# A change to a kernel

A Trainium2 kernel in raw Bass. Each change is traced through the code before it is run; then its result is given, and at the end why.

## The inputs

From the reference program:

~~~python
D_MODEL = 2048
BATCH = 1
SEQ = 256
DEPTH = 2
N_MIXERS = 3
EPS = 1e-6
Q_BLOCK = 128
MLSTM_HEADS = 8
MLSTM_DV = D_MODEL // MLSTM_HEADS
MLSTM_DQK = MLSTM_DV // 2
MLSTM_CHUNK = 128
MLSTM_CONV = 3
MLSTM_QK_CH = 2 * MLSTM_HEADS * MLSTM_DQK
MLSTM_COLS = MLSTM_QK_CH + 2 * MLSTM_HEADS * MLSTM_DV + 4 * MLSTM_HEADS
MLA_HEADS = D_MODEL // 128
MLA_NOPE = 128
MLA_ROPE = 64
MLA_DV = 128
MLA_KV_RANK = 512
ROPE_BASE = 10000.0
MLA_COLS = MLA_HEADS * (MLA_NOPE + MLA_ROPE) + MLA_KV_RANK + MLA_ROPE
DIL_GROUPS = ((128, 1), (512, 4), (2048, 16))
DIL_HEADS = D_MODEL // 256
DIL_DH = 128
DIL_COLS = len(DIL_GROUPS) * 3 * DIL_HEADS * DIL_DH
N_EXPERTS = 16
N_GROUPS = 4
EXPERTS_PER_GROUP = N_EXPERTS // N_GROUPS
TOP_K = 2
D_EXPERT = D_MODEL // 4
kernel_name = "hybrid_mlstm_mla_dilated_moe_encoder"
~~~

The reference program's inputs, by name, type and shape:

~~~text
x: float32 [1, 256, 2048]
norm_mix: float32 [2, 2048]
norm_ffn: float32 [2, 2048]
a_w_in: float32 [1, 2048, 6176]
a_conv_w: float32 [1, 3, 2048]
a_gate_b: float32 [1, 32]
a_out_norm: float32 [1, 2048]
a_w_out: float32 [1, 2048, 2048]
b_w_in: float32 [1, 2048, 3648]
b_kv_norm: float32 [1, 512]
b_w_ukv: float32 [1, 512, 4096]
b_q_norm: float32 [1, 192]
b_k_norm: float32 [1, 192]
b_w_out: float32 [1, 2048, 2048]
c_w_in: float32 [0, 2048, 9216]
c_q_norm: float32 [0, 3, 128]
c_k_norm: float32 [0, 3, 128]
c_w_out: float32 [0, 1024, 2048]
router_w: float32 [2048, 16]
router_b: float32 [16]
moe_w_gate: float32 [2, 16, 2048, 512]
moe_w_up: float32 [2, 16, 2048, 512]
moe_w_down: float32 [2, 16, 512, 2048]
~~~

## The kernel

This version passes the check below. Parts that the changes do not touch are left out, as marked.

~~~python
import concourse.bass as bass
from concourse import mybir
from contextlib import ExitStack
P = 128
D = 2048
SEQ = 256
NT = SEQ // P
DC = D // P
EPS = 1e-6
UNIT_K = 4
UNIT_C = 512
RING = 8
# ... lines 13 to 27 left out
N_EXP = 16
# ... lines 29 to 32 left out
PAIRS = N_EXP // 2
SLOTS = 64
EXTRA = SEQ // SLOTS - 1
OVER_PAIRS = EXTRA * (N_EXP // 2)
PAIR_UNITS = 24
LAYER_PAIRS = PAIRS + OVER_PAIRS
LAYER_GATHERS = LAYER_PAIRS + 1
MIDDLE = PAIRS - 2
C_ID = 0
C_TRI = 128
C_ONE = 256
C_IOTA = 384
C_MASK = 640
C_LT = 896
C_COS = 912
C_SIN = C_COS + 2 * ROPE
C_ALL = C_SIN + 2 * ROPE
MASKED = 1e30
TINY = 1.1754944e-38
V_MIX = 0
V_FFN = 32
V_CONV = 64
V_KV = 112
V_ROWS = 116
V_OUT = 116
V_ALL = 132
U_QK = 0
U_V = U_QK + 16
U_O = U_V + 16
# ... lines 62 to 67 stand in the diff
U_BOUT = U_PAIRS + 5 * (HEADS_B // 2)
# ... lines 69 to 89 stand in the diff
        slots.append(s)
        turns.append(held[s])
    return slots, turns
PLACE, TURN = places()
S_CKV = U_MOE0
S_PAIRS = S_CKV + 4
S_BOUT = S_PAIRS + 5 * (HEADS_B // 2)
S_ALL = S_BOUT + 16
ROW = 40
NORMS = ("n0", "n2")
TURNS = ("h", "n2")
N2_BANKS = (0, 4, 6, 2)
OVER_PE = (("gathered", 4 * OVER_PAIRS + 4), ("a_turned", OVER_PAIRS), ("sel_turned", OVER_PAIRS), ("y_done", 3 * OVER_PAIRS),
           ("scattered", 8 * OVER_PAIRS))
OVER_ACT = (("sig", OVER_PAIRS), ("at_ready", OVER_PAIRS), ("y_ready", 4 * OVER_PAIRS))
OVER_DVE = (("sel_ready", OVER_PAIRS + 1), ("xg_ready", 4 * OVER_PAIRS + 4), ("a_ready", 2 * OVER_PAIRS),
            ("sct_ready", OVER_PAIRS), ("x_added", 8 * OVER_PAIRS), ("y_low", 4 * OVER_PAIRS))
def pair_turn(l, i):
    return LAYER_PAIRS * l + i + (OVER_PAIRS if i >= MIDDLE else 0)
def gather_turn(l, i):
    return LAYER_GATHERS * l + i + (OVER_PAIRS + 1 if i >= MIDDLE else 0)
OUT_BANKS = (((6, 7), (0, 1), (2, 3), (0, 1)), ((6, 7), (4, 5), (1, 3), (0, 2)))
HEAD_ORDER = ((0, 0), (0, 1), (0, 2), (1, 0), (1, 1), (1, 2), (0, 3), (1, 3),
              (2, 0), (2, 1), (2, 2), (2, 3), (3, 0), (3, 1), (3, 2), (3, 3))
OUT_ORDER = ((0, 0), (0, 1), (0, 2), (1, 0), (1, 1), (1, 2), (2, 0), (2, 1),
             (0, 3), (1, 3), (2, 2), (2, 3), (3, 0), (3, 1), (3, 2), (3, 3))
N_PAIR = HEADS_B // 2
class Chain:
    def __init__(self, eng, sem, base=0):
        self.eng, self.sem, self.base, self.n = eng, sem, base, 0
    def __call__(self, ins):
        self.n += 1
        ins.then_inc(self.sem, 1)
        self.eng.wait_ge(self.sem, self.base + self.n)
def trunk(nc, w, out):
# ... lines 125 to 131 left out
    with ctx:
# ... lines 133 to 135 left out
        def sem(name):
            if name not in sems:
                sems[name] = ctx.enter_context(nc.semaphore(name))
            return sems[name]
# ... lines 140 to 142 left out
        def at(name, offset, shape, dt=f32):
            return nc.alloc_sbuf_tensor_at(name, shape, dt, offset=offset)
        def sb(name, shape, dt=f32):
# ... lines 146 to 150 left out
            return at(name, offset, shape, dt)
        X = sb("X", [P, NT, D])
# ... lines 153 to 156 left out
        HI = [sb(f"HI{s}", [P, UNIT_K, UNIT_C], f32r) for s in range(2)]
        OV = [at(f"OV{s}", over_at + s * UNIT_K * UNIT_C * 4, [P, UNIT_K, UNIT_C]) for s in range(4)]
        OVER_DOUBLE = [at(f"OVD{s}", over_at + 2 * s * UNIT_K * UNIT_C * 4, [P, 2, UNIT_K, UNIT_C]) for s in range(2)]
        WIDE_DOUBLE = at("WIDED", over_at - 2 * UNIT_K * UNIT_C * 4, [P, 2, UNIT_K, UNIT_C])
        DOUBLE = {}
        ring, LO = [], []
        for s in range(RING):
            here = top[0]
            if s % 2 == 0:
                DOUBLE[s] = at(f"DOUBLE{s}", here, [P, 2, UNIT_K, UNIT_C])
            ring.append(sb(f"ring{s}", [P, UNIT_K, UNIT_C]))
            LO.append(at(f"LO{s}", here, [P, UNIT_K, UNIT_C], f32r))
        DOUBLE[RING + 2], DOUBLE[RING + 4], DOUBLE[RING + 6] = OVER_DOUBLE[1], WIDE_DOUBLE, OVER_DOUBLE[0]
        CON = sb("CON", [P, C_ALL])
# ... lines 171 to 183 left out
        SSB = sb("SSB", [P, NT, D // UNIT_C])
        TRI_R, ONE_R = (sb(f"{n}_R", [P, P], f32r) for n in ("TRI", "ONE"))
        PS = ctx.enter_context(nc.psum_tensor("PS", [P, 8, 512], f32))
        IDENT = CON[:, C_ID:C_ID + P]
        TRI = CON[:, C_TRI:C_TRI + P]
        ONES = CON[:, C_ONE:C_ONE + P]
        AREA_W = 13760
        area_at = top[0]
        AREA = sb("AREA", [P, AREA_W])
        WGP = [at(f"WG_{n}", area_at + 4 * a, [P, DC, P], f32r) for n, a in (("hi", 4096), ("lo", 6144))]
        WKRP = [at(f"WKR_{n}", area_at + 4 * a, [P, DC, ROPE], f32r) for n, a in (("hi", 10680), ("lo", 11704))]
        CKH = at("CKH", area_at + 4 * 11704, [P, RC, SEQ], f32r)
        CKL = at("CKL", area_at + 4 * 12728, [P, RC, SEQ], f32r)
        def carve(whole, limit, sizes):
            at_, views = 0, {}
            for name, shape in sizes:
# ... lines 200 to 202 left out
                v = whole[:, at_:at_ + n]
# ... lines 204 to 212 left out
        a_ = carve(AREA, AREA_W, [
            ("QKT", (DC, SEQ)), ("VA", (NT, HEADS_A, VW)), ("R", (SEQ,)), ("COLT", (8, ROW)), ("MP", (8,)),
            ("RSEL", (2, 2 * SEQ)), ("KW", (2, P)), ("CS", (2, VW)), ("Z", (2, SEQ)),
            ("NS", (4, VW)), ("DEN", (8,)), ("DT", (2, SEQ)), ("OGS", (NT, UNIT_C))])
        a_["WG"] = a_["RSEL"][:, 0, :].rearrange("p (c n) -> p c n", c=DC)
        a_["T"] = a_["OGS"]
        HTH = at("HTH", area_at, [P, DC, SEQ], f32r)
        HTL = at("HTL", area_at + 4 * DC * SEQ, [P, NT, HEADS_A // 2, 2 * VW], f32r)
        RS = [at(f"RS_{n}", area_at + 4 * (8808 + SEQ * 2 * n), [P, 2 * SEQ], f32r) for n in range(2)]
        XT0 = at("XT0", over_at, [P, DC, SEQ])
        a_.update(carve(XNF, 2 * D, [
            ("PAD", (2, SEQ + 2)), ("CT", (2, SEQ)), ("SGC", (2, SEQ)), ("LI", (SEQ,)),
            ("LF", (SEQ,)), ("T1", (SEQ,)), ("T2", (SEQ,)), ("B", (SEQ,)), ("RQ", (4, SEQ))]))
        b_ = carve(AREA, 11704, [
            ("OT", (DC, SEQ)), ("KVP", (2 * NT, UNIT_C)), ("QP", (NT, PAIR_Q)), ("QG", (DQ_B,)), ("KG", (DQ_B,)),
            ("KR", (NT, ROPE)), ("KRT", (NT, ROPE)), ("KRR", (NT, ROPE)), ("SS", (8,)), ("RT", (8,)), ("RN", (8,)),
            ("HB", (3072,))])
        b_.update(carve(AREA, DC * SEQ, [("CKV", (NT, RANK)), ("FREE", (DC, ROPE)), ("T", (2, 512)), ("JUNK", (RANK,))]))
        b_["WKR"] = AREA[:, 9656:10680].rearrange("p (c n) -> p c n", c=DC)
        b_["T4"] = AREA[:, 4608:6656].rearrange("p (a b) -> p a b", a=4)
        KRX = AREA[0:ROPE, 7424:7680]
        XNT = XNF.rearrange("p (n a b) -> p n a b", n=8, a=4)
        DIAG = a_["R"].rearrange("p (t c) -> p t c", t=NT)
        SQUARE = a_["QKT"].rearrange("p a b -> p (a b)")[:, 0:D]
        def gate_types(v, y):
            return v.rearrange("p c (y d h) -> p c y d h", y=2, d=2)[:, :, y, :, 0:HEADS_A]
        HB = [XNF[:, 0:3072], b_["HB"]]
        SQ = XNF[:, 3072:4096]
        m_ = carve(AREA, 9104, [
            ("XT", (DC, SEQ)), ("SEL", (2, P)), ("SELG", (2, P)), ("XG", (DC, P)), ("SIG", (F,)), ("A", (F,)),
            ("AT", (FC, P)), ("GP", (NT, 2)), ("GS", (1,)),
            ("SC", (NT, N_EXP)), ("SR", (NT, N_EXP)), ("GATE", (NT, N_EXP)),
# ... lines 245 to 250 stand in the diff
        XTF = (XT0, m_["XT"])
        def head_slots(v, g, cols):
            return v[:, :, :].rearrange("p (y s) n -> p s y n", y=2)[:, 2 * g:2 * g + 2, :, cols]
        def pair_slots(v):
            return v.rearrange("p (s y n) -> p s y n", s=2, y=2)
        rows_ = carve(AREA, AREA_W, [("ROWS", (P,)), ("ROWS2", (P,))])
        ROWS, ROWS2 = rows_["ROWS"], rows_["ROWS2"][0:16, :]
        def hb(p, at, shape):
            n = 1
            for s in shape:
                n *= s
            v = HB[p][:, at:at + n]
            if len(shape) == 2:
                v = v.rearrange("p (a b) -> p a b", a=shape[0])
            if len(shape) == 3:
                v = v.rearrange("p (a b c) -> p a b c", a=shape[0], b=shape[1])
            return v
        QN = [hb(0, 256 * p, (NT, NOPE)) for p in range(2)]
        KN = [hb(0, 512 + 256 * p, (NT, NOPE)) for p in range(2)]
        RQ_, RK_, ROT, ROS = (hb(0, 1024 + 256 * n, (NT, 2, ROPE)) for n in range(4))
        QKN = [hb(0, 2048 + 512 * p, (512,)) for p in range(2)]
        QKR = hb(1, 0, (512,))
        PR = [hb(1, 512 + 512 * p, (2, SEQ)) for p in range(2)]
        PT = [hb(1, 1536 + 512 * p, (2, SEQ)) for p in range(2)]
        def pair_sums(a, g):
            return SMA[:, a, :].rearrange("p (t h) -> p t h", t=NT)[:, :, 2 * g:2 * g + 2]
        def vec(at, n=1):
            return VEC[:, ds(at, n)]
        def vec4(at):
            return VEC[:, at:at + 4].unsqueeze(2).broadcast_to([P, 4, P])
        def ps4(bank):
            return PS[:, bank, :].rearrange("p (a b) -> p a b", a=4)
        def unit_arrived(eng, u):
            eng.wait_ge(sem(f"unit_loaded_{PLACE[u]}"), 16 * TURN[u])
        def flat(v):
            return v[:, :, :].rearrange("p k c -> p (k c)")
        def flat4(v):
            return v[:, :, :, :].rearrange("p h k c -> p (h k c)")
        def in_double(u):
            return DOUBLE[PLACE[u] // 2 * 2][:, PLACE[u] % 2, :, :]
        def gate_rows(layer):
            return (w[n][layer].rearrange("e (q p k) f -> e q p (k f)", p=P, k=2 * UNIT_K)
                    for n in ("moe_w_gate", "moe_w_up"))
        def down_rows(layer):
            return w["moe_w_down"][layer].rearrange("e (c p k) d -> e c p (k d)", p=P, k=2)
        def half(v, k):
            return v[:, UNIT_K * UNIT_C * k:UNIT_K * UNIT_C * (k + 1)]
        def expert_sources(wg, wu, wd, i):
            for q in range(2):
                for m in (wg, wu):
                    for e in range(2):
                        yield m[2 * i + e, q]
            for c in range(2):
                for e in range(2):
                    yield wd[2 * i + e, c]
        def stream(s):
            return s if s < S_CKV else s - S_CKV + U_CKV
        def width(s):
            return PAIR_Q if S_PAIRS <= s < S_BOUT and (s - S_PAIRS) % 5 < 4 else UNIT_C
        block = ctx.enter_context(nc.Block())
        @block.sync
        def _(sp):
# ... lines 313 to 319 stand in the diff
                sp.dma_start(flat(slot) if len(src.shape) == 2 else slot[:, :, 0:src.shape[-1]], src)\
                    .then_inc(sem(f"unit_loaded_{PLACE[u]}"), 16)
            def matrix(base, view, blocks, first_col):
                def body(i):
                    for n in range(8):
                        c = first_col + UNIT_C * (2 * i + n // 4)
                        unit(base + n, view[n % 4][:, :, ds(c, UNIT_C)], i)
                if base == 0:
                    body(0)
                    small_loads()
                    base, first_col, blocks = base + 8, first_col + 2 * UNIT_C, blocks - 2
                if blocks == 2:
                    body(0)
                else:
                    with sp.Fori(0, blocks // 2) as i:
                        body(i)
            def k_view(m):
                return m.rearrange("(q k p) c -> q p k c", p=P, k=UNIT_K)
# ... lines 338 to 375 stand in the diff
                sp.dma_start(CON[:, C_TRI:C_ALL], w["consts"][:, C_TRI:C_ALL]).then_inc(sem("tables_loaded"), 16)
                sp.dma_start(RW[:, :, :], w["router_w"].rearrange("(c p) n -> p c n", p=P)).then_inc(sem("router_loaded"), 16)
                sp.dma_start(RB[:, :], w["router_b"].rearrange("(a n) -> a n", a=1).broadcast_to([P, N_EXP]))\
                    .then_inc(sem("router_loaded"), 16)
                sp.wait_ge(sem("wg_zeroed"), 3)
                for d in range(2):
                    for y in range(2):
                        sp.dma_start(GBC[32 * d:32 * d + HEADS_A, y:y + 1],
                                     w["a_gate_b"][0, (2 * d + y) * HEADS_A:(2 * d + y + 1) * HEADS_A]
                                     .rearrange("(h a) -> h a", a=1)).then_inc(sem("gate_bias"), 16)
            for t in range(NT):
                sp.dma_start(X[:, t, :], w["x"][0, t * P:(t + 1) * P, :]).then_inc(sem(f"x_loaded_{t}"), 16)
            a_in = k_view(w["a_w_in"][0])
            matrix(U_QK, a_in, 4, 0)
            matrix(U_V, a_in, 4, QK_CH)
            matrix(U_O, a_in, 4, QK_CH + D)
            a_out = k_view(w["a_w_out"][0])
            for n, (b, k) in enumerate(HEAD_ORDER):
                unit(U_AOUT + n, a_out[k][:, :, ds(UNIT_C * b, UNIT_C)])
            experts(0, U_MOE0)
# ... lines 396 to 402 stand in the diff
            for i in range(HEADS_B // 2):
                for n in range(4):
                    unit(U_PAIRS + 5 * i + n, b_in[n][:, :, i * PAIR_Q:(i + 1) * PAIR_Q])
                if i == 0:
                    sp.wait_ge(sem("x_final"), 8)
                    sp.dma_start(b_["QG"], w["b_q_norm"].broadcast_to([P, DQ_B])).then_inc(sem("qk_gains"), 16)
                    sp.dma_start(b_["KG"], w["b_k_norm"].broadcast_to([P, DQ_B])).then_inc(sem("qk_gains"), 16)
                unit(U_PAIRS + 5 * i + 4, ukv[:, :, i * UNIT_C:(i + 1) * UNIT_C])
            b_out = k_view(w["b_w_out"][0])
            for n, (b, k) in enumerate(OUT_ORDER):
                unit(U_BOUT + n, b_out[k][:, :, ds(UNIT_C * b, UNIT_C)])
            experts(1, U_MOE1)
            for d in range(4):
                sp.wait_ge(sem("x_final"), 8 + 2 * d + 2)
                cols = slice(UNIT_C * d, UNIT_C * (d + 1))
                sp.dma_start(out.rearrange("b (t p) d -> p (b t) d", p=P)[:, :, cols], X[:, :, cols]).then_inc(sem("stored"), 16)
            sp.wait_ge(sem("stored"), 16 * 4)
        @block.gpsimd
        def _(pool):
            pool.dma_start(VFF[:, :, :].rearrange("p l (q k) -> p l q k", k=2 * UNIT_K),
                           w["norm_ffn"].rearrange("l (q p k) -> p l q k", p=P, k=2 * UNIT_K)).then_inc(sem("gains_loaded"), 16)
            for part in WGP:
                pool.memset(part[:, :, :].bitcast(f32), 0.0).then_inc(sem("wg_zeroed"), 1)
            pool.memset(GBC[:, :], 0.0).then_inc(sem("wg_zeroed"), 1)
            for g in range(4):
# ... lines 428 to 435 left out
            for l in range(2):
# ... lines 437 to 449 left out
                wg, wu = gate_rows(l)
                wd = down_rows(l)
                with pool.If(flag > 0):
                    with pool.Fori(0, EXTRA) as q:
                        with pool.Fori(0, PAIRS) as i:
                            j = q * PAIRS + i
                            whole = list(expert_sources(wg, wu, wd, i))
                            srcs = [half(whole[2 * b + e], k) for b in range(PAIR_UNITS // 4) for k in range(2) for e in range(2)]
                            for n, src in enumerate(srcs):
                                pool.wait_ge(sem(f"over_free_{l}"), j * PAIR_UNITS + n + 1)
                                pool.sem_inc(sem("over_turns"), 1)
                                pool.dma_start(flat(OV[n % 4]), src).then_inc(sem(f"over_loaded_{l}_{n % 4}"), 16)
                    pool.wait_ge(sem(f"over_free_{l}"), 4 + OVER_PAIRS * PAIR_UNITS)
                pool.sem_inc(sem("over_done"), 1)
        @block.tensor
        def _(pe):
            used = sem("unit_used")
            def turn_tokens(v, g, t, bank):
                for k in range(4):
                    c = 4 * g + k
                    last = pe.transpose(PS[:, bank, k * P:(k + 1) * P], v[:, t, c * P:(c + 1) * P], IDENT)
                last.then_inc(sem("turned"), 1)
            def three(out, l, r, first, last):
                pe.matmul(out, l[0], r[0], start=first, stop=False)
                pe.matmul(out, l[0], r[1], start=False, stop=False)
                return pe.matmul(out, l[1], r[0], start=False, stop=last)
            def token_unit(s, banks, lhs, k0, first, last, by_block=False, tokens=None, weights_first=False):
                n = width(s)
                high, low = HI[s % 2], LO[PLACE[stream(s)]]
# ... lines 479 to 484 left out
                for blocks in ([0], [1]) if by_block else ([0, 1],):
                    for p, (part, weights, what) in enumerate(passes):
# ... lines 487 to 490 left out
                        for kk in range(UNIT_K):
                            for t in blocks:
                                mm = pe.matmul(PS[:, banks[t], 0:n], lhs(k0 + kk, t)[part], weights[:, kk, 0:n],
                                               start=first and kk == 0 and p == 0, stop=last and kk == UNIT_K - 1 and p == 2)
                    if by_block and blocks == [0]:
                        mm.then_inc(sem("first_block"), 1)
                mm.then_inc(used, 1)
# ... lines 498 to 504 left out
            def router_side(l, free, before):
                def turn(b):
                    for t in range(NT):
                        pe.wait_ge(sem(free), before + 2 * b + t + 1)
                        for k in range(4):
                            c = 4 * b + k
                            last = pe.transpose(PS[:, 4 + t, k * P:(k + 1) * P], X[:, t, c * P:(c + 1) * P], IDENT)
                        last.then_inc(sem("x_turned"), 1)
                def logits(b):
# ... lines 514 to 519 left out
                return turn, logits
# ... lines 521 to 526 left out
            for n in range(8):
# ... lines 528 to 532 left out
                for k in range(4):
                    c = 4 * g + k
                    last = pe.transpose(PS[:, n, k * P:(k + 1) * P], X[:, t, c * P:(c + 1) * P], IDENT)
                last.then_inc(sem("x0_turned"), 1)
            def spread_roots():
                pe.wait_ge(sem("tables_loaded"), 16)
                pe.wait_ge(sem("diag_ready"), 1)
                for t in range(NT):
                    last = pe.matmul(PS[:, 7, t * P:(t + 1) * P], ONES, DIAG[:, t, :], start=True, stop=True)
                last.then_inc(sem("roots_spread"), 1)
            for b in range(4):
                for n in range(4):
# ... lines 545 to 550 left out
                    for p, (weights, tokens) in enumerate(((HI[u % 2], XTH), (HI[u % 2], XTL), (LO[PLACE[u]], XTH))):
# ... lines 552 to 556 left out
                        for ch in range(4):
                            if b >= 2 and n == 0 and p == 0:
                                pe.wait_ge(sem("qk_free"), 4 * (b - 2) + ch + 1)
                            for kk in range(UNIT_K):
                                k = UNIT_K * n + kk
                                last = pe.matmul(PS[:, 4 * (b % 2) + ch, 0:SEQ], weights[:, kk, ch * P:(ch + 1) * P],
                                                 tokens[:, k, :], start=k == 0 and p == 0, stop=k == DC - 1 and p == 2)
                    last.then_inc(used, 1)
                    if b == 0 and n == 2:
                        spread_roots()
            def v_block(b):
# ... lines 568 to 571 left out
                for n in range(4):
                    token_unit(U_V + 4 * b + n, (2 * (b % 2), 2 * (b % 2) + 1), XTP, UNIT_K * n, n == 0, n == 3)
# ... lines 574 to 590 left out
            for h in range(HEADS_A):
                def o_unit(n):
# ... lines 593 to 596 left out
                    token_unit(u, (6, 7), XTP, UNIT_K * q, q == 0, q == 3)
# ... lines 598 to 607 left out
                else:
                    pe.wait_ge(sem("v_free"), 2 * (D // UNIT_C))
# ... lines 610 to 640 left out
            def head_unit(k):
                b, n = HEAD_ORDER[k]
                token_unit(U_AOUT + k, OUT_BANKS[0][b], HTP, UNIT_K * n, n == 0, n == 3, k == 15, chunks("h", n))
            turn, logits = router_side(0, "aout_free", 0)
            pe.wait_ge(sem("router_loaded"), 32)
            pe.wait_ge(sem("o_free"), 2 + HEADS_A)
            for k in range(3):
                head_unit(k)
            pe.wait_ge(sem("intra_ready"), 4 * HEADS_A)
            pe.wait_ge(sem("inter_read"), HEADS_A)
            for t in range(NT):
                pe.wait_ge(sem("xn_ready"), 7 + t)
                turn_tokens(XN, 3, t, 2 + t)
            for k in range(3, 8):
                head_unit(k)
            turn(0)
            pe.wait_ge(sem("xt_tmp"), 8)
            head_unit(8)
            logits(0)
            turn(1)
            head_unit(9)
            logits(1)
            head_unit(10)
            head_unit(11)
            pe.wait_ge(sem("aout_free"), 4)
            head_unit(12)
            turn(2)
            head_unit(13)
            logits(2)
            head_unit(14)
# ... lines 671 to 677 stand in the diff
                pe.matmul(PS[:, 1, N_EXP:2 * N_EXP], TRI_R[:, :], MK[:, 1, :], start=False, stop=True)\
                    .then_inc(sem("positions"), 1)
                pe.matmul(PS[:, 5, 0:N_EXP], ONE_R[:, :], MK[:, 0, :], start=True, stop=False)
                pe.matmul(PS[:, 5, 0:N_EXP], ONE_R[:, :], MK[:, 1, :], start=False, stop=True)\
                    .then_inc(sem("counts"), 1)
            def turn_final(g):
                for t in range(NT):
                    pe.wait_ge(sem("x_final"), 2 * g + t + 1)
                    turn_tokens(X, g, t, N2_BANKS[g] + t)
            def experts(l, base):
                def order(n):
                    return n // 4 * 4 + 2 * (n % 2) + n // 2 % 2
                def gather(m, j, groups=range(4), first=False):
                    pe.wait_ge(sem(m + "sel_ready"), j + 1)
                    for g in groups:
                        bank = 2 + g % 2
                        if first:
                            pe.wait_ge(sem("xn_ffn"), 8 * l + NT * (g + 1))
                        if g >= 2:
                            pe.wait_ge(sem(m + "xg_ready"), 4 * j + g - 1)
                        for k in range(4):
                            c = 4 * g + k
                            for t in range(NT):
                                last = pe.matmul(PS[:, bank, k * P:(k + 1) * P], XN[:, t, c * P:(c + 1) * P],
                                                 m_["SEL"][:, t, :], start=(t == 0), stop=(t == NT - 1))
                        last.then_inc(sem(m + "gathered"), 1)
                def scatter(m, j, d, final=False):
                    pe.wait_ge(sem(m + "y_low"), 4 * j + d + 1)
                    for t in range(NT):
                        if d > 0 and final:
                            pe.wait_ge(sem("x_final"), 8 * l + 2 * d + t - 1)
                        elif d > 0:
                            pe.wait_ge(sem(m + "x_added"), 8 * (j - l) + 2 * d + t - 1)
                        pe.matmul(PS[:, 2 + t, :], SCT[:, t * P:(t + 1) * P], YH[:, d, :], start=True, stop=False)
                        pe.matmul(PS[:, 2 + t, :], SCT[:, t * P:(t + 1) * P], YL[:, d, :], start=False, stop=True)\
# ... lines 713 to 722 stand in the diff
                        if first:
                            gather(m, g, (2 * q, 2 * q + 1), True)
                        for up in range(2):
                            for k in range(2):
                                if first and up == 0:
                                    pe.wait_ge(sem(m + "xg_ready"), 4 * g + 2 * q + k + 1)
                                units = [8 * q + 4 * up + 2 * e + k for e in range(2)]
                                for n in units:
                                    arrived(n)
                                for kk in range(UNIT_K):
                                    c = 8 * q + UNIT_K * k + kk
                                    for e in range(2):
                                        last = pe.matmul(PS[64 * e:64 * e + 64, up, :], m_["XG"][:, c, 64 * e:64 * e + 64],
                                                         slot(units[e])[:, kk, :], start=(c == 0), stop=(c == DC - 1))
                                        if kk == UNIT_K - 1:
                                            finished(last, units[e])
                                if k == 0 and prev and (following or 2 * q + up < 3):
                                    scatter(m, j - 1, 2 * q + up)
                    if following:
                        if prev:
                            pe.wait_ge(sem(m + "x_added"), 8 * (j - l))
                        gather(m, following)
                    elif prev:
                        scatter(m, j - 1, 3)
                    pe.wait_ge(sem(m + "a_ready"), 2 * j + 2)
# ... lines 748 to 757 left out
                    for c in range(FC):
                        units = [16 + 4 * (c // 2) + 2 * e + c % 2 for e in range(2)]
                        for n in units:
                            arrived(n)
                        for d in range(4):
                            if c == 0 and d == 2:
                                pe.wait_ge(sem(m + "sct_ready"), j + 1)
                            for e in range(2):
                                last = pe.matmul(PS[64 * e:64 * e + 64, 4 + d, :], m_["AT"][:, c, 64 * e:64 * e + 64],
                                                 slot(units[e])[:, d, :], start=(c == 0), stop=(c == FC - 1))
                                if d == 3:
                                    finished(last, units[e])
                            if c == FC - 1 and d < 3:
                                last.then_inc(sem(m + "y_done"), 1)
                    if following:
                        pe.wait_ge(sem(m + "xg_ready"), 4 * following + 4)
                m = "m_"
                def overflow():
                    with pe.Fori(0, EXTRA) as q:
                        with pe.Fori(0, PAIRS) as i:
                            k = q * PAIRS + i
                            j, g = k + MIDDLE + LAYER_PAIRS * l, k + MIDDLE + 1 + LAYER_GATHERS * l
                            for d in range(4):
                                scatter(m, j - 1, d)
                            pe.wait_ge(sem(m + "x_added"), 8 * (j - l))
                            gather(m, g)
                            pair(m, j, g, 0, lambda n: pe.wait_ge(sem(f"over_loaded_{l}_{order(n) % 4}"),
                                                                  16 * (PAIR_UNITS // 4) * k + 16 * (order(n) // 4 + 1)),
                                 lambda n: OV[order(n) % 4], sem(f"over_free_{l}"), False, False)
                    gather(m, gather_turn(l, MIDDLE))
# ... lines 788 to 794 stand in the diff
                            overflow()
                        with pe.Else():
                            pe.drain()
                            for name, total in OVER_PE:
                                pe.sem_inc(sem(m + name), total)
                    if i == MIDDLE - 1:
                        flag = pe.value_load(FLAG[0:1, l:l + 1], min_val=0, max_val=1)
                    last_one = i == PAIRS - 1
                    ahead = 0 if last_one else LAYER_GATHERS * l + i + 1 if i < MIDDLE else gather_turn(l, i + 1)
                    pair(m, pair_turn(l, i), gather_turn(l, i), ahead, arrived, lambda n: in_double(u0 + n), used, True,
                         i > 0, i == 0)
                for d in range(4):
                    scatter(m, pair_turn(l, PAIRS - 1), d, True)
                    if l == 0 and d in (1, 2):
                        turn_final(d - 1)
            route(0)
            experts(0, U_MOE0)
            for n in range(4):
                token_unit(S_CKV + n, (0, 1), XTP, UNIT_K * n, n == 0, n == 3, False, chunks("n2", n), True)
                if n < 2:
                    turn_final(n + 2)
            pe.wait_ge(sem("few_lo"), 2)
            for k in range(DC):
                last = three(PS[0:ROPE, 4, 0:SEQ], [v[:, k, :] for v in WKRP], (XTH[:, k, :], XTL[:, k, :]),
                             k == 0, k == DC - 1)
            last.then_inc(sem("krope_done"), 1)
            def q_unit(i, n):
                if n == 0 and i:
                    pe.wait_ge(sem("q_read"), 2 * i)
                token_unit(S_PAIRS + 5 * i + n, (6, 7), XTP, UNIT_K * n, n == 0, n == 3)
# ... lines 825 to 828 left out
            def out_unit(k):
                b, n = OUT_ORDER[k]
                token_unit(S_BOUT + k, OUT_BANKS[1][b], XTP, UNIT_K * n, n == 0, n == 3, k == 15, ("ot_hi", "ot_ready", n + 1))
# ... lines 832 to 904 left out
            turn, logits = router_side(1, "bout_free", 0)
# ... lines 906 to 924 left out
            for b in range(3):
                turn(b)
                out_unit(12 + b)
                logits(b)
            out_unit(15)
            turn(3)
            logits(3).then_inc(sem("logits"), 1)
            route(1)
            experts(1, U_MOE1)
        @block.scalar
        def _(act):
# ... lines 936 to 942 left out
            def high(s):
# ... lines 944 to 946 left out
                    act.wait_ge(sem("unit_used"), stream(s - 2) + 1)
                act.activation(HI[s % 2][:, :, 0:n], ring[PLACE[u]][:, :, 0:n], ACT.Copy).then_inc(sem("hi_ready"), 1)
# ... lines 949 to 958 left out
            for t in range(NT):
# ... lines 960 to 962 left out
                act.activation(SQUARE, X[:, t, :], ACT.Square, accum_out=SSQ[:, t:t + 1]).then_inc(sem("squares"), 1)
# ... lines 964 to 984 left out
                act.wait_ge(sem("unit_used"), U_V + 4 * b + 4)
# ... lines 986 to 1042 left out
                    act.wait_ge(sem("unit_used"), u + 2)
# ... lines 1044 to 1054 left out
            high(U_AOUT + 1)
            high(U_AOUT + 2)
            head_roots(3)
            high(U_AOUT + 3)
            high(U_AOUT + 4)
            high_heads(3)
            def squares(l, free, before, b):
                for t in range(NT):
                    act.wait_ge(sem(free), before + 2 * b + t + 1)
                    xs = (slice(None), t, slice(UNIT_C * b, UNIT_C * (b + 1)))
                    act.activation(XN[xs], X[xs], ACT.Square, accum_out=SSB[:, t, b:b + 1])\
# ... lines 1066 to 1072 left out
            for n in range(5, 16):
                high(U_AOUT + n)
# ... lines 1075 to 1085 left out
            def experts(l, base):
                act.wait_ge(sem("logits"), l + 1)
# ... lines 1088 to 1091 left out
                for g in range(4):
                    q, k = g // 2, UNIT_K * (g % 2)
                    for t in range(NT):
                        act.activation(XN[:, t, UNIT_C * g:UNIT_C * (g + 1)].rearrange("p (k j) -> p k j", k=UNIT_K),
                                       X[:, t, :].rearrange("p (q j k) -> p q k j", q=2, k=2 * UNIT_K)[:, q, k:k + UNIT_K, :],
# ... lines 1097 to 1111 left out
                def main(i, j):
                    pair("m_", j, lambda n: act.wait_ge(sem("unit_used"), base + PAIR_UNITS * i + n))
# ... lines 1114 to 1116 left out
                with act.If(flag > 0):
                    with act.Fori(0, EXTRA) as q:
                        with act.Fori(0, PAIRS) as i:
                            k = q * PAIRS + i
                            pair("m_", k + MIDDLE + LAYER_PAIRS * l,
                                 lambda n: act.wait_ge(sem(f"over_free_{l}"), 4 + PAIR_UNITS * k + n))
# ... lines 1123 to 1126 left out
                for i in range(MIDDLE, PAIRS):
                    main(i, pair_turn(l, i))
            experts(0, U_MOE0)
# ... lines 1130 to 1145 left out
            act.wait_ge(sem("unit_used"), U_CKV + 4)
# ... lines 1147 to 1164 left out
                act.wait_ge(sem("unit_used"), U_PAIRS + 5 * i + 4)
# ... lines 1166 to 1171 left out
                act.wait_ge(sem("unit_used"), U_PAIRS + 5 * i + 5)
# ... lines 1173 to 1249 left out
            experts(1, U_MOE1)
        @block.vector
        def _(dve):
# ... lines 1253 to 1258 left out
            def low(s):
                u, n = stream(s), width(s)
                dve.wait_ge(sem("hi_ready"), s + 1)
                tt(LO[PLACE[u]][:, :, 0:n], ring[PLACE[u]][:, :, 0:n], HI[s % 2][:, :, 0:n], ALU.subtract)\
# ... lines 1263 to 1301 left out
                dve.wait_ge(sem("unit_used"), U_QK + 4 * (c // 4) + 4)
# ... lines 1303 to 1347 left out
            def one(v, d, at):
                rows = slice(0, 32) if d == 0 else slice(32, ROW)
                return v[rows, at:at + 1]
# ... lines 1351 to 1361 left out
            for d, at in ((0, P - 1), (1, P)):
                tt(one(MP, d, 0), one(B, d, at), one(R, d, at), ALU.add)
                last = ts(one(MP, d, 1), one(R, d, at), -1.0, None, ALU.mult)
# ... lines 1365 to 1402 left out
            dve.tensor_copy(ONES_R[0:ROW, :], ONES[0:ROW, :])
            dve.tensor_copy(TRI_R[:, :], TRI)
            dve.tensor_copy(ONE_R[:, :], ONES)
            stage(0)
            low(U_O)
            for h in range(HEADS_A):
# ... lines 1409 to 1439 left out
                if h == HEADS_A - 1:
                    low(U_AOUT + 1)
# ... lines 1442 to 1462 left out
            low(U_AOUT + 2)
            scale_heads(3)
            low(U_AOUT + 3)
            heads_turned(3, (2, 3))
            def add(l, free, until, b):
                for t in range(NT):
# ... lines 1469 to 1471 left out
                        dve.wait_ge(sem("unit_used"), until)
                    xs = X[:, t, UNIT_C * b:UNIT_C * (b + 1)]
                    tt(xs, PS[:, OUT_BANKS[l][b][t], :], xs, ALU.add).then_inc(sem(free), 1)
            def columns(l, gain, b):
# ... lines 1476 to 1479 left out
            def rooted(n, out):
                dve.wait_ge(sem("square_parts"), 8 * (n + 1))
                link(red(SSQ[:, 0:2], SSB[:, :, :], AX.X, ALU.add))
# ... lines 1483 to 1485 left out
            def route(l):
# ... lines 1487 to 1499 left out
                link(red(G3, G2.rearrange("p (a i) -> p a i", i=4), AX.X, ALU.add))
                link(stt(G5, G3, 1.5, SR.rearrange("p t e -> p (t e)"), ALU.is_lt, ALU.mult))
                link(red(G6[:, 0:8], G5.rearrange("p (a i) -> p a i", i=4), AX.X, ALU.add))
# ... lines 1503 to 1508 left out
                link(red(G6[:, 8:16], G2[:, 0:32].rearrange("p (a i) -> p a i", i=4), AX.X, ALU.add))
# ... lines 1510 to 1514 left out
                link(red(G5[:, 0:2], GATE, AX.X, ALU.add))
# ... lines 1516 to 1520 left out
            def counted(l):
                G5 = m_["G5"]
                dve.wait_ge(sem("counts"), l + 1)
                link(red(G5[:, 4:5], PS[:, 5, 0:N_EXP], AX.X, ALU.max))
                ts(FLAG[:, l:l + 1], G5[:, 4:5], float(SLOTS), None, ALU.is_gt).then_inc(sem("routed"), 1)
                dve.wait_ge(sem("routed"), l + 1)
            def experts(l):
                SEL, SELG, KEY, GATE = m_["SEL"], m_["SELG"], m_["KEY"], m_["GATE"]
                def chosen(out, i, first):
                    shape = [P, NT, 2, SLOTS]
                    slots = CON[:, ds(C_IOTA + first, SLOTS)].unsqueeze(1).unsqueeze(1).broadcast_to(shape)
                    return tt(out.rearrange("p t (e s) -> p t e s", e=2), slots,
                              KEY[:, :, ds(2 * i, 2)].unsqueeze(3).broadcast_to(shape), ALU.is_equal)
                def select(m, i, first):
                    chosen(SEL, i, first).then_inc(sem(m + "sel_ready"), 1)
                def select_again(m, j, i, first):
                    chosen(SELG, i, first)
                    dve.tensor_copy(m_["GP"], GATE[:, :, ds(2 * i, 2)])
                def add_block(m, j, d, counted):
                    for t in range(NT):
                        dve.wait_ge(sem(m + "scattered"), 8 * j + 2 * d + t + 1)
                        xs = X[:, t, d * UNIT_C:(d + 1) * UNIT_C]
# ... lines 1543 to 1552 left out
                def pair(m, j, following, ahead, products, prev, i, first):
                    select_again(m, j, i, first)
                    if following:
                        select(m, i + 1, first)
# ... lines 1557 to 1567 left out
                    elif prev:
# ... lines 1569 to 1578 left out
                base = (U_MOE0, U_MOE1)[l]
# ... lines 1580 to 1583 left out
                def main(i, j, following, ahead, prev):
                    pair(m, j, following, lambda: ahead, lambda n: dve.wait_ge(sem("unit_used"), base + PAIR_UNITS * i + n), prev, i, 0)
# ... lines 1586 to 1589 left out
                with dve.If(flag > 0):
                    dve.drain().then_inc(sem(f"over_free_{l}"), 4)
                    with dve.Fori(0, EXTRA) as q:
                        with dve.Fori(0, PAIRS) as i:
                            k = q * PAIRS + i
# ... lines 1595 to 1599 left out
                            pair(m, j, False, None, lambda n: dve.wait_ge(sem(f"over_free_{l}"), 4 + PAIR_UNITS * k + n), False, i, start)
# ... lines 1601 to 1606 left out
                for i in range(MIDDLE, PAIRS):
                    main(i, pair_turn(l, i), i < PAIRS - 1, gather_turn(l, i + 1), True)
                for d in range(4):
                    add_block(m, pair_turn(l, PAIRS - 1), d, "x_final")
# ... lines 1611 to 1617 left out
            for n in range(4, 8):
                low(U_AOUT + n)
            add(0, "aout_free", U_AOUT + 7, 0)
            low(U_AOUT + 8)
            add(0, "aout_free", U_AOUT + 8, 1)
            columns(0, V_FFN, 0)
            low(U_AOUT + 9)
            columns(0, V_FFN, 1)
            for n in range(10, 14):
                low(U_AOUT + n)
            add(0, "aout_free", U_AOUT + 12, 2)
            low(U_AOUT + 14)
            columns(0, V_FFN, 2)
            low(U_AOUT + 15)
            add(0, "aout_free", U_AOUT + 16, 3)
            columns(0, V_FFN, 3)
# ... lines 1634 to 1653 left out
            for t in range(NT):
                link(tt(b_["JUNK"][:, 0:RANK], CKV[:, t, :], CKV[:, t, :], ALU.mult))
                link(red(SSQ[:, t:t + 1], b_["JUNK"][:, 0:RANK], AX.X, ALU.add))
# ... lines 1657 to 1675 left out
            link(red(MPB[:, 0:2], KRR, AX.X, ALU.add))
# ... lines 1677 to 1681 left out
            def q_sums(i):
# ... lines 1683 to 1685 left out
                link(red(SS[:, 0:4], SQ[:, 0:NT * PAIR_Q].rearrange("p (a c) -> p a c", a=4), AX.X, ALU.add))
            def k_sums(i):
# ... lines 1688 to 1692 left out
                link(red(SS[:, 4:8], SQ[:, 0:4 * NOPE].rearrange("p (a c) -> p a c", a=4), AX.X, ALU.add))
# ... lines 1694 to 1724 left out
            def maxima(i):
                for p in range(2):
                    dve.wait_ge(sem("scores_b"), 2 * i + p + 1)
                    red(SM[:, p, 0:2], PS[:, 2 * p:2 * p + 2, 0:SEQ], AX.X, ALU.max,
# ... lines 1729 to 1770 left out
            columns(1, V_FFN + 16, 0)
            add(1, "bout_free", U_BOUT + 12, 2)
            low(S_BOUT + 13)
            columns(1, V_FFN + 16, 1)
            low(S_BOUT + 14)
            columns(1, V_FFN + 16, 2)
            low(S_BOUT + 15)
            add(1, "bout_free", U_BOUT + 16, 3)
            columns(1, V_FFN + 16, 3)
# ... lines 1780 to 1815 left out
~~~

## The check

Each version is built for the chip and then run in the instruction-level simulator with its race detector on. The run must end, and the outputs must be finite and agree with the reference within bounds. A version can fail by a data race, a semaphore race, a deadlock, NaN or inf, wrong values, a read of memory that it has not written, or a refusal by the build. The simulator fills memory that was never written with NaN and refuses most reads of bytes that still belong to an earlier tile.

## Change 1, to the kernel above

~~~diff
--- before.py
+++ after.py
@@ -62,6 +62,8 @@
 U_AOUT = U_O + 16
 U_MOE0 = U_AOUT + 16
 WIDE = 2 * RING
+ONCE = 2
+EARLY = WIDE + ONCE
 HALVES = 4
 U_CKV = U_MOE0 + PAIRS * PAIR_UNITS
 U_PAIRS = U_CKV + 4
@@ -69,21 +71,30 @@
 U_MOE1 = U_BOUT + 16
 PAIR_Q = 2 * DQ_B
 U_ALL = U_MOE1 + PAIRS * PAIR_UNITS
+FINE = 56
+SINGLES = ({6, 7, 10, 11, *range(EARLY, FINE)}, {6, 7, 10, 11, 12, 13, 16, 17, *range(EARLY, FINE)})
+def in_turn(k):
+    return k // 4 * 4 + (0, 2, 1, 3)[k % 4]
+def before_in_slot(k):
+    return k - EARLY if k < 2 * WIDE else k - WIDE
+def expert(u):
+    return U_MOE0 <= u < U_CKV or u >= U_MOE1
+def split(u):
+    k, singles = (u - U_MOE0, SINGLES[0]) if u < U_CKV else (u - U_MOE1, SINGLES[1])
+    return expert(u) and (k in singles or k >= PAIRS * PAIR_UNITS - HALVES)
 def places():
-    slots, turns, held = [], [], [0] * WIDE
-    def expert(u):
-        return U_MOE0 <= u < U_CKV or u >= U_MOE1
-    def split(u):
-        return any(end - HALVES <= u < end for end in (U_CKV, U_ALL))
+    slots, turns, held = [], [], [0] * EARLY
+    def seat(k):
+        return k if k < WIDE - ONCE else k + ONCE if k < WIDE else (k - ONCE) % WIDE
     for u in range(U_ALL):
         if u < U_MOE0:
             s = u % RING
         elif u < U_CKV:
-            s = (u - U_MOE0) % WIDE
+            s = seat(u - U_MOE0)
         elif u < U_MOE1:
             s = (u - U_CKV) % RING
         else:
-            k = (u - U_MOE1) % WIDE
+            k = seat(u - U_MOE1)
             s = (k + U_MOE1 - U_CKV) % RING if k < RING else k
         if not expert(u) or s % 2 == 0 or split(u):
             held[s] += 1
@@ -245,6 +256,7 @@
             ("KEY", (NT, N_EXP)), ("G1", (NT * 4 * N_EXP,)), ("G2", (NT * 4 * N_EXP,)),
             ("G3", (NT * N_EXP,)), ("G4", (NT * N_EXP,)), ("G5", (NT * N_EXP,)), ("G6", (NT * N_EXP,))])
         DOUBLE[RING] = at(f"DOUBLE{RING}", area_at + 4 * 9664, [P, 2, UNIT_K, UNIT_C])
+        DOUBLE[WIDE] = at(f"DOUBLE{WIDE}", area_at, [P, 2, UNIT_K, UNIT_C])
         YH, YL = (at(f"Y_{n}", area_at + 4 * a, [P, 4, UNIT_C], f32r) for n, a in (("hi", 0), ("lo", 2048)))
         SCT = at("SCT", area_at + 4 * 9392, [P, SEQ], f32r)
         MK = at("MK", area_at + 4 * 9104, [P, NT, N_EXP], f32r)
@@ -313,7 +325,7 @@
             used = sem("unit_used")
             def unit(u, src, i=0):
                 if U_CKV <= u < U_CKV + RING:
-                    sp.wait_ge(used, u - WIDE + 1)
+                    sp.wait_ge(used, U_MOE0 + in_turn(u - U_MOE0 - WIDE + ONCE) + 1)
                 elif u >= RING:
                     sp.wait_ge(used, u - RING + 1 + 8 * i)
                 slot = ring[PLACE[u]]
@@ -338,38 +350,63 @@
             def experts(layer, base):
                 wg, wu = gate_rows(layer)
                 wd = down_rows(layer)
-                def room(u):
-                    if u - base >= WIDE:
-                        sp.wait_ge(used, u - WIDE + 2)
-                    elif u - base < RING:
-                        sp.wait_ge(used, u - RING + 2)
-                    elif u - base > RING:
-                        sp.wait_ge(used, base)
-                        if layer == 0 and u - base == RING + 6:
-                            sp.wait_ge(sem("logits"), 1)
+                def room(k, units):
+                    last = max(in_turn(before_in_slot(k + n)) for n in range(units))
+                    sp.wait_ge(used, base + last + 1)
                 def double(u, src):
-                    room(u)
                     sp.dma_start(flat4(DOUBLE[PLACE[u]]), src).then_inc(sem(f"unit_loaded_{PLACE[u]}"), 16)
+                def single(u, src):
+                    sp.dma_start(in_double(u).rearrange("p k c -> p (k c)"), half(src, u % 2))\
+                        .then_inc(sem(f"unit_loaded_{PLACE[u]}"), 16)
+                first = list(expert_sources(wg, wu, wd, 0))
+                def early(k):
+                    double(base + k, first[k // 2])
+                def early_half(k):
+                    single(base + k, first[k // 2])
                 if layer == 0:
+                    sp.wait_ge(used, U_AOUT)
+                    early(12)
                     sp.wait_ge(sem("xt_ready"), 8)
+                    early(8)
                 else:
                     sp.wait_ge(sem("ot_ready"), 4)
-                double(base + RING, list(expert_sources(wg, wu, wd, 0))[RING // 2])
+                    early(8)
+                for k in (0, 2, 4):
+                    sp.wait_ge(used, base + k - RING + 2)
+                    early(k)
+                if layer:
+                    early_half(12)
+                    early_half(16)
+                sp.wait_ge(used, base - 1)
+                early_half(6)
+                early_half(10)
+                sp.wait_ge(used, base)
+                early_half(7)
+                early_half(11)
+                if layer == 0:
+                    early(14)
+                    sp.wait_ge(sem("logits"), 1)
+                    early(16)
+                else:
+                    early_half(13)
+                    early_half(17)
+                    sp.wait_ge(sem("logits"), 2)
+                    early(14)
+                all_of = [src for i in range(PAIRS) for src in expert_sources(wg, wu, wd, i)]
+                for k in sorted(range(EARLY, FINE), key=lambda k: in_turn(before_in_slot(k))):
+                    room(k, 1)
+                    single(base + k, all_of[k // 2])
                 for i in range(PAIRS):
                     if i == MIDDLE:
                         sp.wait_ge(sem("over_done"), layer + 1)
-                    srcs = list(expert_sources(wg, wu, wd, i))
-                    whole = srcs if i < PAIRS - 1 else srcs[:-HALVES // 2]
-                    for n, src in enumerate(whole):
-                        if i or 2 * n != RING:
-                            double(base + PAIR_UNITS * i + 2 * n, src)
-                u = base + PAIRS * PAIR_UNITS - HALVES
-                for k in range(2):
-                    for e in range(2):
-                        if k == 0:
-                            room(u + 2 * e)
-                        sp.dma_start(DOUBLE[PLACE[u + 2 * e]][:, k, :, :].rearrange("p k c -> p (k c)"), half(srcs[-2 + e], k))\
-                            .then_inc(sem(f"unit_loaded_{PLACE[u + 2 * e + k]}"), 16)
+                    for n in range(PAIR_UNITS // 2):
+                        k = PAIR_UNITS * i + 2 * n
+                        if FINE <= k < PAIRS * PAIR_UNITS - HALVES:
+                            room(k, 2)
+                            double(base + k, all_of[k // 2])
+                for k in sorted(range(PAIRS * PAIR_UNITS - HALVES, PAIRS * PAIR_UNITS), key=in_turn):
+                    room(k, 1)
+                    single(base + k, all_of[k // 2])
             def small_loads():
                 sp.dma_start(a_["WG"], w["a_w_in"][0].rearrange("(c p) n -> p c n", p=P)[:, :, QK_CH + 2 * D:])\
                     .then_inc(sem("wg_loaded"), 16)
@@ -396,7 +433,7 @@
             b_in = k_view(w["b_w_in"][0])
             for n in range(4):
                 unit(U_CKV + n, b_in[n][:, :, Q_COLS:Q_COLS + RANK])
-            sp.wait_ge(used, U_CKV - WIDE + RING + 2)
+            sp.wait_ge(used, U_CKV - WIDE + RING + ONCE + 2)
             sp.dma_start(b_["WKR"], w["b_w_in"][0].rearrange("(c p) n -> p c n", p=P)[:, :, Q_COLS + RANK:])\
                 .then_inc(sem("wkr_loaded"), 16)
             ukv = w["b_w_ukv"][0].rearrange("(k p) c -> p k c", p=P)
@@ -671,7 +708,11 @@
             head_unit(15)
             turn(3)
             logits(3).then_inc(sem("logits"), 1)
+            def keep_on(bank, *columns):
+                for n in columns:
+                    pe.matmul(PS[:, bank, 0:n], ONES, X[:, 0, 0:n], start=True, stop=True)
             def route(l):
+                keep_on(0, 512, 512, 512, 512)
                 pe.wait_ge(sem("mask_ready"), l + 1)
                 pe.matmul(PS[:, 1, 0:N_EXP], TRI_R[:, :], MK[:, 0, :], start=True, stop=True)
                 pe.matmul(PS[:, 1, N_EXP:2 * N_EXP], ONE_R[:, :], MK[:, 0, :], start=True, stop=False)
@@ -713,10 +754,7 @@
                             .then_inc(sem(m + "scattered"), 1)
                 def pair(m, j, g, following, arrived, slot, consumed, whole, prev, first=False):
                     def finished(mm, n):
-                        if not whole:
-                            mm.then_inc(consumed, 1)
-                        elif n % 2:
-                            mm.then_inc(consumed, 2)
+                        mm.then_inc(consumed, 1)
                     if not first:
                         pe.wait_ge(sem(m + "xg_ready"), 4 * g + 4)
                     for q in range(2):
@@ -788,7 +826,7 @@
                 for i in range(PAIRS):
                     u0 = base + PAIR_UNITS * i
                     def arrived(n):
-                        if n % 2 == 0 or (i == PAIRS - 1 and n >= PAIR_UNITS - HALVES):
+                        if n % 2 == 0 or split(u0 + n):
                             unit_arrived(pe, u0 + n)
                     if i == MIDDLE:
                         with pe.If(flag > 0):
~~~

### Trace

1. Hunks in order.
 - Constants and `places()`: ONCE=2, EARLY=18, FINE=56, `SINGLES`, `in_turn`, `before_in_slot`, a new `seat`; 18 slots.
 - `DOUBLE[WIDE]`: a new view at `area_at`, 4096 words.
 - `unit`: the `used` wait for units U_CKV..U_CKV+7.
 - SP `experts`: order, halves and waits of the expert loads.
 - WKR load: wait raised by ONCE.
 - PE `keep_on`: four fp32 matmuls into PSUM bank 0 at the start of `route`.
 - PE `finished`: always adds 1.
 - PE `arrived`: waits for odd units where `split`.

2. Numbers. U_AOUT=48, U_MOE0=64, U_CKV=256, U_PAIRS=260, U_BOUT=300, U_MOE1=316, U_ALL=508; each layer has 192 expert units.
 - `seat`: k=0..13 sit in 0..13; 14, 15 in 16, 17; 16, 17 in 14, 15; 18 in 0; 31 in 13; 32 in 14; 34 in 0; 188..191 in 10..13.
 - `before_in_slot`: 18→0, 31→13, 32→16 (seat 14), 34→18 (seat 0), 56→40 (both seat 6). Every predecessor is the last holder of its slot.
 - The layer 1 remap `(k + U_MOE1 - U_CKV) % RING` gives (k+4)%8 for k<8 and leaves even seats even.

3. Does `used` count in the order `in_turn` assumes? PE runs `units = [8 * q + 4 * up + 2 * e + k for e in range(2)]`, so a group runs 0, 2, 1, 3, and the down loop does the same. With one increment per unit, unit n is counted at `base + in_turn(n) + 1`. The Trainium skill's TensorE page says matmuls complete in program order, so a count names the units done. Totals at multiples of four equal the old totals. The overflow form of `pair` already counted by ones, and its ACT and DVE waits take the same n. Some n arguments are left out.

4. Do load semaphores match TURN? An even unit adds one turn and gets one DMA, either `double` or `single`. An odd unit adds one only if `split`.
 - Layer 0 halves: 6, 7, 10, 11. Whole: 0, 2, 4, 8, 12, 14, 16.
 - Layer 1 halves: 6, 7, 10, 11, 12, 13, 16, 17. Whole: 0, 2, 4, 8, 14.
 - Then 18..55 and 188..191 are halves, 56..186 doubles.
 - These sets equal `SINGLES` plus the last HALVES, and PE waits `if n % 2 == 0 or split(u0 + n)`. Unit 15 sits in slot 17 on the double's semaphore, `unit_loaded_16`, which PE awaits at unit 14, and 14 runs before 15. No load is unawaited and none is awaited twice.

5. Can the SP order deadlock? First trips: k=18 waits base+1, k=20 (before 2) base+2, k=19 base+3, k=21 base+4. The sorted thresholds rise; units 14 and 15 have no successor. A middle trip: k=56 waits for max(40, 42)+1 = base+43, k=58 for base+44. The last are 188, 190, 189, 191 at base+173..176. A load's threshold lies well before the unit itself in PE order, and all loads issued before it have lower thresholds. `over_done` is still awaited before k=144, and everything below 144 is issued before it. No cycle.

6. Early loads into ring slots. For k=0, `used` ≥ base-6 covers units base-8 and base-7, the slot's holders; k=2 and 4 likewise. Half 6 takes the slot of unit base-2 and waits base-1; half 7 takes that of base-1 and waits base. In layer 1 these are slots 2 and 3, held by 314 and 315. This closes.

7. Early loads over other tensors. Slot 10 is OV2/OV3, slot 14 OV0/OV1 and slot 12 `WIDE_DOUBLE`; the declarations of `over_at` and XTH/XTL fall in lines 153 to 156, left out.
 - Is slot 12 in layer 0 too early at U_AOUT? Output heads read `HTP`, kept in AREA, and the XTP readers printed before the heads end with U_O+15, unit 47. `used` ≥ 48 covers them if that memory is XTH.
 - Slot 14 in layer 0 is XT0's place; `logits` ≥ 1 precedes `early(16)`. Its matmuls are the last XT0 readers.
 - In layer 1, `early_half(12)` and `(16)` follow `used` ≥ 314, so OUT_ORDER entries through (3,1) are done. The remaining (3,2) and (3,3) read chunks 8..15, while a first half of 2048 words is chunks 0..7. Halves 13 and 17 wait for base.
 - Halves 10 and 11 wait as the parities of HI[0] (unit base-2) and HI[1] (base-1) require. The waits are consistent; the addresses cannot be fully confirmed.

8. Who else owns `DOUBLE[WIDE]`, AREA words 0..4095? HTH, m_ XT, YH (0..2047) and YL (2048..4095).
 - Layer 0: `early(14)` follows `used` ≥ base, so every HTH read is done; `XTF` names XT0 for the first layer.
 - Layer 1: m_ XT is read by logits, and `early(14)` waits `logits` ≥ 2.
 - YH/YL of pair 0 are evacuated down products, which need `y_done` or the final count, both later on PE than units 14 and 15. No later unit returns to slots 16 or 17.
 - SEL starts at word 4096 and XG at 4608, so neither overlaps. Closed by the PE order.

9. Leaving the layer. Unit 256 waits 64+in_turn(178)+1, and 178 sits in slot 0; unit 263 waits on 185, slot 7. Both are the last holders. WKR begins at word 9656, in slot 8, whose last holders are 186 and 187 (counts 186 and 188). 256-16+8+2+2=252=64+188, exact.
 The last four units now end in slots 10..13 rather than 12..15, so could ACT's `high(S_CKV)` overwrite slot 10? Its own wait, `stream(s - 2) + 1`, is only 63. ACT's `experts(0, U_MOE0)` comes first, and the d=3 product has no `y_done` (`d < 3`), so its own signal is the unit count of 24. The exact ACT line is left out; what is printed gives d=3 no other signal of its own.

10. `keep_on` in bank 0. Layer 0's fourth block uses banks (0, 1), layer 1's (0, 2). `add` reads them and increments aout_free or bout_free; `turn(3)` waits for 7 and 8 of that count before its transposes, so bank 0 is evacuated before `route`.
 Could logits live in bank 0? Logits accumulate across head_unit(12), which starts a group in banks 0 and 1. Per the Trainium skill's PSUM page that would clear their written bits, so the passing code cannot keep them there.
 X[:, 0, 0:512] got its add before `turn(0)`; its next writer waits on `scattered`, later on PE. ONES and X are fp32 in SBUF, and 512 fp32 columns fill one bank. The next user of bank 0 is PE's gate product with `start`. Nothing reads the filler.

11. Overflow. OV spans slots 10, 11, 14, 15. Loads of pair 6 onward still wait `over_done`, and pool starts only after the DVE drain raises `over_free`, behind pair 5's products. The new seating does not change that.

12. Weighing. No fault follows from printed lines. The riskiest new access is `DOUBLE[WIDE]` over HTH, XT and YH/YL, closed by `sp.wait_ge(used, base)` in layer 0 and `sp.wait_ge(sem("logits"), 2)` in layer 1. What remains is the unprinted layout behind slot 12 and the unprinted ACT waits. The forecast is a pass.

Verdict before the run: it passes the check (chance of passing: 83 in 100).

### Result

The version passed the check. It also gave the right result on a Trainium2 chip.

## Why change 1 passed

A near version failed with a data race:

~~~text
RaceCondition: Single-core race (core 0)
WRITE(OVD0_59) without proper synchronization with prior op WRITE(OVD0_59) that updates unit_loaded_14 to 16, but this WRITE only waited on unit_loaded_14 >= 0. Both are SDMA packets (numbered per (queue, engine) ring, over the whole run, in the order their producers registered them): prior is packets on HWDGE queue of SP (qSPDynamicHW) engines 0,1,2,3,4,5,6,7,8,9,10,11,12,13,14,15 (#84 on engine 0); current is packets on HWDGE queue of SP (qSPDynamicHW) engines 0,1,2,3,4,5,6,7,8,9,10,11,12,13,14,15 (#94 on engine 0): same ring (engine 0), but no packet from #84 up to (not including) #94 carri [cut]
[cut]
~~~

From that version to this one (the hunks that bear on the fault; 3 others are left out):

~~~diff
--- before.py
+++ after.py
@@ -72,5 +72,10 @@
 PAIR_Q = 2 * DQ_B
 U_ALL = U_MOE1 + PAIRS * PAIR_UNITS
-SINGLES = ({6, 7, 10, 11, 18, 19, 20, 21}, {6, 7, 10, 11, 12, 13, 16, 17, 18, 19, 20, 21})
+FINE = 56
+SINGLES = ({6, 7, 10, 11, *range(EARLY, FINE)}, {6, 7, 10, 11, 12, 13, 16, 17, *range(EARLY, FINE)})
+def in_turn(k):
+    return k // 4 * 4 + (0, 2, 1, 3)[k % 4]
+def before_in_slot(k):
+    return k - EARLY if k < 2 * WIDE else k - WIDE
 def expert(u):
     return U_MOE0 <= u < U_CKV or u >= U_MOE1
@@ -346,9 +351,7 @@
                 wg, wu = gate_rows(layer)
                 wd = down_rows(layer)
-                def room(u):
-                    if u - base >= EARLY:
-                        sp.wait_ge(used, u - EARLY + 2)
-                    else:
-                        sp.wait_ge(used, u - RING + 2)
+                def room(k, units):
+                    last = max(in_turn(before_in_slot(k + n)) for n in range(units))
+                    sp.wait_ge(used, base + last + 1)
                 def double(u, src):
                     sp.dma_start(flat4(DOUBLE[PLACE[u]]), src).then_inc(sem(f"unit_loaded_{PLACE[u]}"), 16)
@@ -390,23 +393,19 @@
                     sp.wait_ge(sem("logits"), 2)
                     early(14)
-                for n, k in enumerate((18, 20, 19, 21)):
-                    sp.wait_ge(used, base + n + 1)
-                    early_half(k)
+                all_of = [src for i in range(PAIRS) for src in expert_sources(wg, wu, wd, i)]
+                for k in sorted(range(EARLY, FINE), key=lambda k: in_turn(before_in_slot(k))):
+                    room(k, 1)
+                    single(base + k, all_of[k // 2])
                 for i in range(PAIRS):
                     if i == MIDDLE:
                         sp.wait_ge(sem("over_done"), layer + 1)
-                    srcs = list(expert_sources(wg, wu, wd, i))
-                    whole = srcs if i < PAIRS - 1 else srcs[:-HALVES // 2]
-                    for n, src in enumerate(whole):
-                        u = base + PAIR_UNITS * i + 2 * n
-                        if u - base >= EARLY + 4:
-                            room(u)
-                            double(u, src)
-                u = base + PAIRS * PAIR_UNITS - HALVES
-                for k in range(2):
-                    for e in range(2):
-                        if k == 0:
-                            room(u + 2 * e)
-                        single(u + 2 * e + k, srcs[-2 + e])
+                    for n in range(PAIR_UNITS // 2):
+                        k = PAIR_UNITS * i + 2 * n
+                        if FINE <= k < PAIRS * PAIR_UNITS - HALVES:
+                            room(k, 2)
+                            double(base + k, all_of[k // 2])
+                for k in sorted(range(PAIRS * PAIR_UNITS - HALVES, PAIRS * PAIR_UNITS), key=in_turn):
+                    room(k, 1)
+                    single(base + k, all_of[k // 2])
             def small_loads():
                 sp.dma_start(a_["WG"], w["a_w_in"][0].rearrange("(c p) n -> p c n", p=P)[:, :, QK_CH + 2 * D:])\
@@ -752,8 +755,5 @@
                 def pair(m, j, g, following, arrived, slot, consumed, whole, prev, first=False):
                     def finished(mm, n):
-                        if not whole or (first and n < 4):
-                            mm.then_inc(consumed, 1)
-                        elif n % 2:
-                            mm.then_inc(consumed, 2)
+                        mm.then_inc(consumed, 1)
                     if not first:
                         pe.wait_ge(sem(m + "xg_ready"), 4 * g + 4)
~~~

The likeliest break was slot reuse once 18 slots are filled a single time and 16 are cycled after that. `seat` sends k=16 and k=32 both to slot 14, since (16-2)%16 = (32-2)%16 = 14. The reuse distance is therefore 18 for k=18..31 and 16 from k=32 on.

From k=22 on the near version had one distance, `sp.wait_ge(used, u - EARLY + 2)`. For k=32 this waits for base+16, so units 0..15 are done, while units 16 and 17 still hold slot 14. Its `finished` added 2 on the odd unit, so unit 17 brought the count to base+18, two more than was awaited. PE awaits `unit_loaded_14` before unit 16. At base+16 nothing shows that the first load landed. The message says this: two WRITEs of OVD0, the prior one setting `unit_loaded_14` to 16, the later having waited on >= 0. It does not name the units; k=16 and k=32 of layer 0 are the likely pair.

Here `return k - EARLY if k < 2 * WIDE else k - WIDE` gives 16 and 17, and `room` waits base+17 and base+19, with one increment per unit. The rule, from code and message: a load must wait for a count that proves its slot's previous load was consumed.

The trace in hindsight. Step 2 decided it: "32→16 (seat 14)" is the reuse the near version missed; steps 3 and 5 tie it to the count. One step is false. Step 9: "WKR begins at word 9656, in slot 8"; `DOUBLE[RING]` starts at word 9664, so WKR begins 8 words before it and overlaps from there; the wait of 252 is right. Step 8's list of owners is incomplete: `QKT` and `OT` also fill AREA words 0..4095.

Step 7 (the places of XTH, XTL and HI), step 9's `high(S_CKV)` question and step 10's bank for the logits rest on left-out lines. The simulator pass settles them for the checker on these inputs; the chip run gave the right result but does not prove each ordering. Whether the overflow branch of step 11 was taken is not shown.

To carry over. When some slots of a load ring are used once and the rest cycle, recompute each load's previous holder on both sides of the switch, and check that the awaited count in the consumer's real order includes that holder.
